# A change to a kernel

A Trainium2 kernel in raw Bass. Each change is traced through the code before it is run; then its result is given, and at the end why.

## The inputs

From the reference program:

~~~python
D_MODEL = 1024
BATCH = 1
SEQ = 1024
DEPTH = 1
N_META = 16
ATTN_WIDTH = D_MODEL // 2
SSM_WIDTH = D_MODEL - ATTN_WIDTH
N_ATTN_HEADS = 4
QK_DIM = ATTN_WIDTH // N_ATTN_HEADS // 2
V_DIM = 2 * QK_DIM
ROT_DIM = QK_DIM // 4
ROPE_THETA = 500000.0
SSM_GROUP = 16
N_SSM_GROUPS = SSM_WIDTH // SSM_GROUP
SSM_STATE = 64
D_FF = -(-8 * D_MODEL // (3 * 256)) * 256
Q_BLOCK = 128
EPS = 1e-6
QK_COLS = N_ATTN_HEADS * QK_DIM
V_COLS = N_ATTN_HEADS * V_DIM
IN_COLS = 4 * QK_COLS + V_COLS + SSM_WIDTH
_first_inputs = first_inputs
_narrow_inputs = first_inputs
MIX_WIDTH = D_MODEL
HEAD_DIM = 64
A_WIDTH = MIX_WIDTH // 2
B_WIDTH = MIX_WIDTH - A_WIDTH
A_GROUPS = A_WIDTH // HEAD_DIM
A_GROUP_DIM = A_WIDTH // A_GROUPS
B_HEADS = B_WIDTH // HEAD_DIM
CHUNK = 128
D_FF_2 = ((8 * D_MODEL // 3 + 255) // 256) * 256
COL_A_U = 0
COL_A_V = COL_A_U + A_WIDTH
COL_B_Q = COL_A_V + A_WIDTH
COL_B_K = COL_B_Q + B_WIDTH
COL_B_V = COL_B_K + B_WIDTH
COL_B_F = COL_B_V + B_WIDTH
def setup_inputs(seed=0):
    out = dict(first_inputs(seed))
    for name, value in second_inputs(seed + 1).items():
        if name != "x":
            out[name + "_2"] = value
    return out
def setup_inputs(seed=0):
    import zlib
    import numpy as np
    out = dict(_drawn_inputs(seed))
    spreads = {}
    factors = {}
    for name, (base, spread) in spreads.items():
        noise = np.random.default_rng([zlib.crc32(name.encode()), seed]).standard_normal(out[name].shape)
        drawn = base * np.exp(spread * noise) if base else spread * noise
        out[name] = __import__('jax').numpy.asarray(drawn.astype(out[name].dtype))
    for name, factor in factors.items():
        out[name] = (out[name] * factor).astype(out[name].dtype)
    return out
~~~

## The kernel

This version passes the check below. Parts that the changes do not touch are left out, as marked.

~~~python
import math
from contextlib import ExitStack
import concourse.bass as bass
from concourse import mybir
F32 = mybir.dt.float32
F32R = mybir.dt.float32r
BF16 = mybir.dt.bfloat16
I32 = mybir.dt.int32
ALU = mybir.AluOpType
ACT = mybir.ActivationFunctionType
AX = mybir.AxisListType
P = 128
D = 1024
KT_D = D // P
SEQ = 1024
NT = SEQ // P
META = 16
L1 = SEQ + META
HALF = 512
D_FF = 2816
NF = D_FF // P
NP = NF // 2
PAIR_ORDER = ((0, 0), (0, 1), (1, 0), (1, 1), (0, 2), (1, 2))
EPS = 1e-6
LN_EPS = 1e-5
TC = 8
NCH = L1 // TC
MCH = META // TC
GR = 32
HG = 16
ST = 64
GB = 4
NTAU = TC + 1
NSLOT = 12
NRAW = 4
NH1, NH2 = 4, 8
LAM_INIT = 0.8 - 0.6 * math.exp(-0.3 * 0)
NEG = -1.0e30
RSQRT_MAGIC = 0x5F3759DF
BASE = 16512
O_WH = 8192
O_RAW = O_WH + NSLOT * 4096
O_X = O_RAW + NRAW * 2048
O_H = O_X + 66560
O_FREE = O_H + 51456
O_END = 212832
def build(nc, io):
    ctx = ExitStack()
    with ctx:
        _program(nc, io, ctx)
def _program(nc, io, ctx):
    ps = ctx.enter_context(nc.psum_tensor("ps", [P, 8, 512], F32))
    sems = {}
    def sem(name):
        if name not in sems:
            sems[name] = ctx.enter_context(nc.semaphore(name))
        return sems[name]
    def at(name, shape, dt, off):
        n = 2 if dt == BF16 else 4
        for s in shape[1:]:
            n *= s
        assert off + n <= O_END, (name, off, n)
        return nc.alloc_sbuf_tensor_at(name, shape, dt, offset=BASE + off)
    def bc(ap, axis, n):
        a = ap.unsqueeze(axis)
        shape = list(a.shape)
        shape[axis] = n
        return a.broadcast_to(shape)
# ... lines 69 to 80 left out
    h_dram = [nc.dram_tensor(f"h{n}", (SEQ, D), F32, kind="Internal").ap() for n in range(3)]
    ud = nc.dram_tensor("ud", (HALF, TC, NCH), F32, kind="Internal").ap()
    yd = nc.dram_tensor("yd", (HALF, TC, NCH), F32, kind="Internal").ap()
    cd = nc.dram_tensor("cd", (NH2, SEQ), F32, kind="Internal").ap()
    def rows(ap, i):
        return ap[i * P:(i + 1) * P, :]
    met = sem("stage_met")
    count = {"n": 0}
    def meet(eng, k):
        eng.drain().then_inc(met, 1)
        eng.wait_ge(met, 3 * k)
    def chain(eng, name):
        s = sem(name)
        n = [0]
        def link(ins):
            n[0] += 1
            ins.then_inc(s, 1)
            eng.wait_ge(s, n[0])
        return link
    def rsqrt(v, link, x, out, a, b, scale, eps, factor=1.0):
        link(v.tensor_scalar(a, x, scale, eps, ALU.mult, ALU.add))
        link(v.tensor_scalar(b.bitcast(I32), a.bitcast(I32), 1, None, ALU.logical_shift_right))
        link(v.tensor_scalar(out.bitcast(I32), b.bitcast(I32), -1.0, float(RSQRT_MAGIC), ALU.mult, ALU.add))
        for n in range(3):
            link(v.tensor_tensor(b, out, out, ALU.mult))
            link(v.tensor_tensor(b, b, a, ALU.mult))
            link(v.tensor_scalar(b, b, -0.5, 1.5, ALU.mult, ALU.add))
            link(v.tensor_tensor(out, out, b, ALU.mult))
        if factor != 1.0:
            link(v.tensor_scalar(out, out, factor, None, ALU.mult))
    ROUND = 12582912.0
# ... lines 112 to 126 left out
    def unit(dram, c0):
        n0 = len(stream)
        for k in range(dram.shape[0] // P):
            stream.append(dram[k * P:(k + 1) * P, c0:c0 + 512])
        return n0
    w_in = io["w_in"][0]
    w_in2 = io["w_in_2"][0]
    U_U, U_K, U_Q, U_V = (unit(w_in, c) for c in (1536, 512, 0, 1024))
    U_GLU = unit(io["w_glu"][0], 0)
# ... lines 136 to 139 left out
    EVEN, ODD, HIGH = [0, 2, 4, 6], [1, 3, 5, 7], [8, 9, 10, 11]
# ... lines 141 to 143 left out
    before = [max([n for n in range(t) if slot[n] == slot[t]], default=-1) for t in range(len(stream))]
    raw_in = [sem(f"raw_in{j}") for j in range(NRAW)]
    w_split, w_hi, w_free = sem("w_split"), sem("w_hi"), sem("w_free")
    def sp_weights(sp, n0, n1):
        for n in range(n0, n1):
            if n >= NRAW:
                sp.wait_ge(w_split, n - NRAW + 1)
            sp.dma_start(raw[:, n % NRAW, :], stream[n]).then_inc(raw_in[n % NRAW], 16)
# ... lines 152 to 167 left out
    def three(pe, out, lhs, rhs, first, last):
        pe.matmul(out, lhs[0], rhs[0], start=first, stop=False)
        pe.matmul(out, lhs[0], rhs[1], start=False, stop=False)
        return pe.matmul(out, lhs[1], rhs[0], start=False, stop=last)
# ... lines 172 to 174 left out
    def pe_step(pe, n, work):
        if n >= 2:
            pe.wait_ge(emptied[n % 2], n // 2)
        work(3 * (n % 2)).then_inc(step_done, 1)
    def chunks_of(c0, n):
        parts = -(-n // 512)
        size = -(-n // (parts * TC)) * TC
        return [(c0 + a, min(size, n - a)) for a in range(0, n, size)]
# ... lines 183 to 217 left out
        def __init__(self, tag, tiles, src, nseg, width, gain, xs, dst, cols, factor=1.0, w=None, turn=0):
            self.turn = turn
            self.tag, self.tiles, self.src, self.nseg, self.width = tag, tiles, src, nseg, width
            self.gain, self.xs, self.dst, self.cols, self.factor = gain, xs, dst, cols, factor
            self.w = w or (lambda i: P)
            self.nk = width // P
            self.scaled, self.turned = sem(tag + "_scaled"), sem(tag + "_turned")
            self.hi, self.lo, self.sq = sem(tag + "_hi"), sem(tag + "_lo"), sem(tag + "_sq")
        def n0(self):
            return self.turn * self.tiles * self.nk // 4
        def halves(self):
            for i in range(self.tiles):
                for b in range(0, self.nk, 4):
                    yield i, b
        def act(self, act, junk, before=None):
# ... lines 233 to 248 left out
        def bank(self, n):
            return n % 6
# ... lines 251 to 295 left out
        def __init__(self, n, m, gain, res, res_dram, out_dram, turn_gain=None, xs=None, x=None, banks=None):
            self.n, self.m, self.gain, self.res = n, m, gain, res
            self.res_dram, self.out_dram = res_dram, out_dram
            self.turn_gain, self.xs, self.x, self.banks = turn_gain, xs, x, banks
            self.res_in = [sem(f"post_res{j}") for j in range(2)]
            self.sq, self.rooted, self.normed, self.h = (sem("post_" + k) for k in ("sq", "rooted", "normed", "h"))
            self.sq2, self.rooted2, self.scaled = sem("turn_h_sq"), sem("turn_h_rooted"), sem("turn_h_scaled")
            self.turned, self.hi, self.lo = sem("turn_h_turned"), sem("turn_h_hi"), sem("turn_h_lo")
        def tiles(self, i):
            return self.n * NT + i
        def sp_res(self, sp, i):
            if i == 0 and stored[0]:
                sp.wait_ge(sem("stored"), stored[0])
            if i >= 2:
                sp.wait_ge(self.h, self.tiles(i - 1))
            sp.dma_start(self.res[:, i % 2, :], rows(self.res_dram, i)).then_inc(self.res_in[i % 2], 16)
        def sp_store(self, sp, i):
            sp.wait_ge(self.h, self.tiles(i + 1))
            sp.dma_start(rows(self.out_dram, i), self.m[:, i, :]).then_inc(sem("stored"), 16)
            stored[0] += 16
        def act_sq(self, act, i):
            self.act_square(act, i, 0, self.sq)
        def act_sq2(self, act, i):
            act.wait_ge(self.h, self.tiles(i + 1))
            self.act_square(act, i, 1, self.sq2)
        def act_square(self, act, i, col, done):
            if squared:
                act.wait_ge(*squared[-1])
            squared.append((done, self.tiles(i + 1)))
            nc.scalar.activation(junk_b[:, :], self.m[:, i, :], ACT.Square, scale=1.0 / 32,
                                 accum_out=stat[:, i, col:col + 1]).then_inc(done, 1)
        def act_hi(self, act, i):
            for b in range(2):
                act.wait_ge(self.turned, 2 * self.tiles(i) + b + 1)
                src = ps[:, self.banks[i][b], :].rearrange("p (k c) -> p k c", k=4)
                nc.scalar.copy(self.x[0][:, 4 * b:4 * b + 4, i * P:(i + 1) * P], src).then_inc(self.hi, 1)
        def pool_root(self, pool, i, col, squares, rooted):
            pool.wait_ge(squares, self.tiles(i + 1))
            nc.gpsimd.tensor_scalar(tmpa[:, i, col:col + 1], stat[:, i, col:col + 1], EPS, None, ALU.add)\
                .then_inc(root_eps, 1)
            eps_added[0] += 1
            pool.wait_ge(root_eps, eps_added[0])
            nc.gpsimd.tensor_tensor(rst[:, i, col:col + 1], tmpa[:, i, col:col + 1], mhalf[:, 0:1], ALU.pow)\
                .then_inc(rooted, 1)
        def pool_root1(self, pool, i):
            self.pool_root(pool, i, 0, self.sq, self.rooted)
        def pool_root2(self, pool, i):
            self.pool_root(pool, i, 1, self.sq2, self.rooted2)
        def dve_norm(self, v, i):
            v.wait_ge(self.rooted, self.tiles(i + 1))
            v.scalar_tensor_tensor(self.m[:, i, :], self.m[:, i, :], rst[:, i, 0:1], self.gain[:, 0:D],
                                   ALU.mult, ALU.mult).then_inc(self.normed, 1)
        def dve_res(self, v, i):
            v.wait_ge(self.res_in[i % 2], 16 * (self.tiles(i) // 2 + 1))
            v.wait_ge(self.normed, self.tiles(i + 1))
            v.tensor_tensor(self.m[:, i, :], self.m[:, i, :], self.res[:, i % 2, :], ALU.add).then_inc(self.h, 1)
        def dve_scale(self, v, i):
            v.wait_ge(self.rooted2, self.tiles(i + 1))
            if self.tiles(i) >= 2:
                v.wait_ge(self.turned, 2 * self.tiles(i - 1))
            v.scalar_tensor_tensor(self.xs[:, i % 2, :], self.m[:, i, :], rst[:, i, 1:2], self.turn_gain[:, 0:D],
                                   ALU.mult, ALU.mult).then_inc(self.scaled, 1)
        def dve_lo(self, v, i):
            c = slice(i * P, (i + 1) * P)
            for b in range(2):
                k = slice(4 * b, 4 * b + 4)
                v.wait_ge(self.hi, 2 * self.tiles(i) + b + 1)
                v.tensor_tensor(self.x[1][:, k, c], ps[:, self.banks[i][b], :].rearrange("p (k c) -> p k c", k=4),
                                self.x[0][:, k, c].bitcast(F32), ALU.subtract).then_inc(self.lo, 1)
        def pe_turn(self, pe, i):
            pe.wait_ge(self.scaled, self.tiles(i + 1))
            for b in range(2):
                bank = self.banks[i][b]
                used = [2 * j + c for j in range(i + 1) for c in range(2) if self.banks[j][c] == bank and 2 * j + c < 2 * i + b]
                if used:
                    pe.wait_ge(self.lo, 2 * self.tiles(0) + used[-1] + 1)
                for k in range(4):
                    t = pe.transpose(ps[:, bank, k * P:(k + 1) * P],
                                     self.xs[:, i % 2, (4 * b + k) * P:(4 * b + k + 1) * P], ident[:, :])
                t.then_inc(self.turned, 1)
        def x_ready(self, pe, i):
            pe.wait_ge(self.lo, 2 * self.tiles(i + 1))
    stored = [0]
    loads = {}
    def load(eng, name, dst, src):
        loads[name] = loads.get(name, 0) + 16
        eng.dma_start(dst, src).then_inc(sem("in_" + name), 16)
    def loaded(eng, name, n=1):
        eng.wait_ge(sem("in_" + name), 16 * n)
    def rowb(ap):
        return ap.partition_broadcast(P)
# ... lines 387 to 399 left out
    def w1(i):
        return META if i == 0 else P
    def col1(i):
        return 0 if i == 0 else META + (i - 1) * P
# ... lines 404 to 416 left out
    def pe_plan(pe, plan, base, x, xk, between=None):
        for j, (kind, u0, m) in enumerate(plan):
            if kind in ("u", "k", "q", "q2", "k2"):
                c0, n = (META, SEQ) if kind == "q" else (0, SEQ) if kind in ("q2", "k2") else (0, L1)
                pe_step(pe, base + j, fm_work(pe, u0, 8, m, x, c0, n))
            elif kind == "v":
                pe_step(pe, base + j, tm_work(pe, u0, 8, xk, col1(m), w1(m), m == 0, m == 8))
            else:
                pe_step(pe, base + j, tm_work(pe, u0, 8, xk, m * P, P, m == 0, m == 7))
            if between:
                between(pe, j)
    x1k = [(x1h[:, k, :], x1l[:, k, :]) for k in range(KT_D)]
    def store_u(act, m):
        act.wait_ge(emptied[m % 2], m // 2 + 1)
        act.dma_start(ud[m * P:(m + 1) * P, :, :], ust[:, :, :]).then_inc(u_out[m % 2], 16)
# ... lines 432 to 457 left out
    def act_cp(out, in_, scale):
        return nc.scalar.activation(out, in_, ACT.Copy, scale=scale)
    def dve_cp(out, in_, scale):
        return nc.vector.tensor_scalar(out, in_, scale, None, ALU.mult)
# ... lines 462 to 464 left out
    HR = 8
    def sp_rope(sp):
        sp.wait_ge(rope_clear, 1)
        for n, (t, m, w, pos, step) in enumerate(rope_jobs):
            sp.wait_ge(emptied[step % 2], step // 2 + 1)
            if n >= 1:
                sp.wait_ge(rope_free, n)
            for r in (0, ST):
                sp.dma_start(rope_t[r:r + HR, 0:w], t[r + HR:r + 2 * HR, m, :]).then_inc(rope_in, 16)
                sp.dma_start(rope_t[r + HR:r + 2 * HR, 0:w], t[r:r + HR, m, :]).then_inc(rope_in, 16)
# ... lines 475 to 525 left out
    PN = {}
    def pv(name):
        if name not in PN:
            PN[name] = len(PN)
            assert len(PN) <= 38
        return par[:, PN[name], :]
# ... lines 532 to 548 left out
    def pe_ssm_params(pe):
        loaded(pe, "ssm_c", 4)
        for r, t in c_jobs:
            tr = pe.transpose(ps[:, 6 + r, t * P:(t + 1) * P], craw[:, r, t, :, :], ident[:, :])
        tr.then_inc(ssm_tr, 1)
        loaded(pe, "ssm_a", 4)
        pe.wait_ge(c_copied, 1)
        for r in range(2):
            tr = pe.transpose(ps[:, 6, r * GR:(r + 1) * GR], araw[:, r, :, :], ident[0:GR, 0:GR])
        tr.then_inc(ssm_tr, 1)
    def dve_ssm_turned(v, link):
        v.wait_ge(ssm_tr, 1)
        link(v.tensor_copy(cR[:, :, :].rearrange("p g h -> p (g h)"), ps[:, 6, :]))
        v.tensor_copy(cI[:, :, :].rearrange("p g h -> p (g h)"), ps[:, 7, :]).then_inc(c_copied, 1)
        v.wait_ge(ssm_tr, 2)
        link(v.tensor_copy(pv("are"), ps[:, 6, 0:GR]))
        link(v.tensor_copy(pv("aim"), ps[:, 6, GR:2 * GR]))
    def cmul(v, link, outr, outi, xr, xi, yr, yi, t1, t2):
        link(v.tensor_tensor(t1, xi, yi, ALU.mult))
        link(v.tensor_tensor(outr, xr, yr, ALU.mult))
        link(v.tensor_tensor(outr, outr, t1, ALU.subtract))
        link(v.tensor_tensor(t2, xi, yr, ALU.mult))
        link(v.tensor_tensor(outi, xr, yi, ALU.mult))
        link(v.tensor_tensor(outi, outi, t2, ALU.add))
    trig_in, trig_out = sem("trig_in"), sem("trig_out")
    TWO_PI_1, TWO_PI_2, TWO_PI_3 = 6.28125, 0.0019350051879882812, 3.0199159819e-07
    def act_ssm_params(act):
        act.wait_ge(trig_in, 1)
        nc.scalar.activation(pv("sin"), pv("rang"), ACT.Sin)
        nc.scalar.activation(pv("sinh"), pv("rang"), ACT.Sin, scale=0.5).then_inc(trig_out, 1)
# ... lines 579 to 656 left out
                     tab_t[:, :, 0:b], tab_t[:, :, 32:32 + b])
            n += w
        loaded(v, "ssm_d")
        link(v.tensor_tensor(dsk[:, :, :], bc(ddT[:, :], 2, HG), bc(ident[0:HG, 0:HG], 1, GR), ALU.mult))
        link(v.memset(msb[:, :, :, :], 0.0))
    NB = GR // GB
    b_f = sem("ssm_rows_built")
    b_et = sem("ssm_in_rows_built")
    b_k = sem("ssm_lags_done")
    b_kst = sem("ssm_lags_out")
    b_e = sem("ssm_in_ready")
    b_m = [sem("ssm_toeplitz0"), sem("ssm_toeplitz1")]
    b_s = sem("ssm_sums")
    b_z = sem("ssm_states_ready")
    b_y = sem("ssm_y_done")
    b_yc = sem("ssm_y_copied")
    b_yo = [sem("ssm_y_out0"), sem("ssm_y_out1")]
    yd_v = yd.rearrange("(g h) t c -> t h g c", h=HG)
    ud_v = ud.rearrange("(g h) s c -> s h g c", h=HG)
    b_sr = sem("ssm_sums_read")
    def sp_ssm(sp):
        def lags(n):
            sp.wait_ge(b_kst, n + 1)
            if n >= 2:
                sp.wait_ge(b_y, n - 1)
            for s in range(TC):
                sp.dma_start(msb[(TC - 1 - s) * HG:(TC - s) * HG, n % 2, :, s * HG:P],
                             kst[0:HG, :, 0:P - s * HG]).then_inc(b_m[n % 2], 16)
        lags(0)
        for n in range(NB):
            if n + 1 < NB:
                lags(n + 1)
            sp.wait_ge(b_yc, n + 1)
            for t in range(TC):
                sp.dma_start(yd_v[t, :, n * GB:(n + 1) * GB, :],
                             yb[t * HG:(t + 1) * HG, n % 2, :, :]).then_inc(b_yo[n % 2], 16)
    def pool_ssm(pool):
        s = sem("ssm_pool_chain")
        done = [0]
        def link(ins):
            done[0] += 1
            ins.then_inc(s, 1)
            pool.wait_ge(s, done[0])
        p = nc.gpsimd
        for n in range(NB):
            g = slice(n * GB, (n + 1) * GB)
            fa, fb, et = fA[:, n % 3], fB[:, n % 3], eT[:, n % 2]
            if n >= 3:
                pool.wait_ge(b_y, n - 2)
            if n >= 2:
                pool.wait_ge(b_k, n - 1)
            cr, ci = (bc(t[:, g, :], 2, NTAU) for t in (cR, cI))
            a, b = (bc(t[:, g, :], 3, HG) for t in (pA, pB))
            br, bi = (bc(t[:, g, :], 2, TC) for t in (bR, bI))
            ae, be = (bc(t[:, g, 0:TC], 3, HG) for t in (pA, pB))
            p.tensor_tensor(et, bi, be, ALU.mult)
            link(p.tensor_tensor(etmp[:, :, :, :], br, ae, ALU.mult))
            link(p.tensor_tensor(et, etmp[:, :, :, :], et, ALU.subtract))
            p.tensor_tensor(fa, cr, a, ALU.mult)
            link(p.tensor_tensor(ftmp[:, :, :, :], ci, b, ALU.mult))
            link(p.tensor_tensor(fa, fa, ftmp[:, :, :, :], ALU.subtract))
            p.tensor_tensor(fb, cr, b, ALU.mult)
            link(p.tensor_tensor(ftmp[:, :, :, :], ci, a, ALU.mult))
            ins = p.tensor_tensor(fb, fb, ftmp[:, :, :, :], ALU.add)
            ins.then_inc(b_et, 1)
    def dve_ssm_in(v, link, n):
        g = slice(n * GB, (n + 1) * GB)
        v.wait_ge(b_k, n + 1)
        if n >= 1:
            v.wait_ge(b_m[(n - 1) % 2], 128 * ((n - 1) // 2 + 1))
        if n >= 2:
            v.wait_ge(b_s, n - 1)
        lag = ps[0:HG, 0, :].rearrange("p (g c) -> p g c", g=GB)
        v.tensor_copy(kst[0:HG, :, HG:P], lag[:, :, HG:P])
        v.tensor_tensor(kst[0:HG, :, 0:HG], lag[:, :, 0:HG], dsk[:, g, :], ALU.add).then_inc(b_kst, 1)
        tr = ps[:, 1, :].rearrange("p (g c) -> p g c", g=GB)
        ea, eb = eA[:, n % 2], eB[:, n % 2]
        v.tensor_copy(ea[:, :, 0:ST], tr[:, :, 0:ST])
        v.tensor_scalar(ea[:, :, ST:P], tr[:, :, ST:P], -1.0, None, ALU.mult)
        v.tensor_scalar(eb[:, :, 0:ST], tr[:, :, ST:P], -1.0, None, ALU.mult)
        v.tensor_scalar(eb[:, :, ST:P], tr[:, :, 0:ST], -1.0, None, ALU.mult).then_inc(b_e, 1)
    def dve_ssm(v, link):
        dve_ssm_in(v, link, 0)
        for n in range(NB):
            g = slice(n * GB, (n + 1) * GB)
            if n + 1 < NB:
                dve_ssm_in(v, link, n + 1)
            v.wait_ge(b_s, n + 1)
            if n >= 2:
                v.wait_ge(b_y, n - 1)
            zcn, zsn = zc[:, n % 2], zs[:, n % 2]
            for h in range(2):
                gg = slice(n * GB + 2 * h, n * GB + 2 * h + 2)
                jj = slice(2 * h, 2 * h + 2)
                sa = ps[:, 2 + h, 0:2 * NCH].rearrange("p (g c) -> p g c", g=2)[:, :, 0:NCH - 1]
                sb = ps[:, 4 + h, 0:2 * NCH].rearrange("p (g c) -> p g c", g=2)[:, :, 0:NCH - 1]
                v.tensor_tensor(zin[:, jj, 1:NCH], sa, ctab[:, gg, 1:NCH], ALU.mult)
                ins = v.tensor_tensor(zsn[:, jj, 1:NCH], sb, stab[:, gg, 1:NCH], ALU.mult)
            ins.then_inc(b_sr, 1)
            v.wait_ge(b_sr, n + 1)
            link(v.tensor_tensor(zin[:, :, 1:NCH], zin[:, :, 1:NCH], zsn[:, :, 1:NCH], ALU.add))
            v.memset(zcn[:, :, 0:1], 0.0)
            for j in range(GB):
                gi = n * GB + j
                ins = v.tensor_tensor_scan(zcn[:, j, 1:NCH], pv("m8")[:, gi:gi + 1].broadcast_to([P, NCH - 1]),
                                           zin[:, j, 1:NCH], 0.0, ALU.mult, ALU.add)
            link(ins)
            link(v.scalar_tensor_tensor(zsn, zcn, -1.0, stab[:, g, :], ALU.mult, ALU.mult))
            v.tensor_tensor(zcn, zcn, ctab[:, g, :], ALU.mult).then_inc(b_z, 1)
    def act_ssm(act):
        for n in range(NB):
            act.wait_ge(b_y, n + 1)
            if n >= 2:
                act.wait_ge(b_yo[n % 2], 128 * (n // 2))
            for h in range(2):
                ins = nc.scalar.copy(yb[:, n % 2, 2 * h:2 * h + 2, :],
                                     ps[:, 6 + h, 0:2 * NCH].rearrange("p (g c) -> p g c", g=2))
            ins.then_inc(b_yc, 1)
    def pe_ssm(pe):
        def rows_in(n):
            pe.wait_ge(b_et, n + 1)
            if n >= 1:
                pe.wait_ge(b_e, n)
            for j in range(GB):
                pe.transpose(ps[:, 1, j * P:(j + 1) * P], eT[:, n % 2, j], ident[:, :])
            for j in range(GB):
                mm = pe.matmul(ps[0:HG, 0, j * P:(j + 1) * P], bm[:, n * GB + j, :],
                               fA[:, n % 3, j, 0:TC, :], start=True, stop=True)
            mm.then_inc(b_k, 1)
        def sums(n):
            pe.wait_ge(b_e, n + 1)
            if n >= 1:
                pe.wait_ge(b_sr, n)
            for which, src in ((2, eA), (4, eB)):
                for j in range(GB):
                    mm = pe.matmul(ps[:, which + j // 2, (j % 2) * NCH:(j % 2 + 1) * NCH], src[:, n % 2, j, :],
                                   us[:, n * GB + j, :], start=True, stop=True)
            mm.then_inc(b_s, 1)
        rows_in(0)
        loaded(pe, "us", TC)
        sums(0)
        rows_in(1)
        for n in range(NB):
            if n + 1 < NB:
                sums(n + 1)
            if n + 2 < NB:
                rows_in(n + 2)
            pe.wait_ge(b_z, n + 1)
            pe.wait_ge(b_m[n % 2], 128 * (n // 2 + 1))
            if n >= 1:
                pe.wait_ge(b_yc, n)
            for j in range(GB):
                out = ps[:, 6 + j // 2, (j % 2) * NCH:(j % 2 + 1) * NCH]
                pe.matmul(out, msb[:, n % 2, j, :], us[:, n * GB + j, :], start=True, stop=False)
                pe.matmul(out, fA[:, n % 3, j, 1:NTAU, :], zc[:, n % 2, j, :], start=False, stop=False)
                mm = pe.matmul(out, fB[:, n % 3, j, 1:NTAU, :], zs[:, n % 2, j, :], start=False, stop=True)
            mm.then_inc(b_y, 1)
    def load_us(eng):
        for j in range(2):
            eng.wait_ge(u_out[j], 32)
        for s in range(TC):
            load(eng, "us", us[(TC - 1 - s) * HG:(TC - s) * HG, :, :], ud_v[s])
    class Attention:
        def __init__(self, tag, q, k, v, out, heads, dv, meta, maps, ex, atb, bias=None, neglam=None):
            self.tag, self.q, self.k, self.v, self.out = tag, q, k, v, out
            self.heads, self.dv, self.meta, self.maps = heads, dv, meta, maps
            self.ex, self.atb, self.bias, self.neglam = ex, atb, bias, neglam
            if maps == 2:
                self.items = [(h, i) for h in range(heads) for i in range(NT)]
            else:
                self.items = [(h, i) for g in range(0, heads, 2) for i in range(NT) for h in (g, g + 1)]
            names = ("s0", "s1", "max0", "max1", "exp0", "exp1", "prob", "turned", "evac0", "evac1", "pv",
                     "o_out")
            self.s = {n: sem(f"{tag}_{n}") for n in names if maps == 2 or n not in ("s1", "max1", "exp1", "prob")}
            self.batches = []
            for n, (h, i) in enumerate(self.items):
                full = [(meta + t * P, P, t + (1 if meta else 0)) for t in range(i + 1)]
                tiles = full + ([(0, meta, 0)] if meta else [])
                for b in range(0, len(tiles), 4):
                    self.batches.append((n, tiles[b:b + 4]))
            self.first = {}
            for b, (n, _) in enumerate(self.batches):
                self.first.setdefault(n, b)
            self.first[len(self.items)] = len(self.batches)
            self.beside_long = {b for n in range(len(self.items)) if self.items[n][1] == NT - 3
                                for b in self.steps(n)}
        def ncols(self, i):
            return self.meta + (i + 1) * P
        def base(self, n, m):
            return 3 * m if self.maps == 2 else 2 * (n % 2)
        def score(self, n, m, c0, c1):
            b = self.base(n, m)
            return ps[:, b:b + (3 if self.maps == 2 else 2), :].rearrange("p b c -> p (b c)")[:, c0:c1]
        def obank(self, n):
            if self.maps == 2:
                return ps[:, 5 + 2 * (n % 2), 0:self.dv]
            return ps[:, 4 + n % 2, 0:self.dv]
        def tbank(self, b):
            if self.maps == 2:
                return 6 if b % 2 == 0 or b in self.beside_long else 2
            return 6 + b % 2
        def bank_free(self, pe, bank, b):
            last = [p for p in range(max(b, 0)) if self.tbank(p) == bank]
            if last:
                pe.wait_ge(self.s[f"evac{last[-1] % 2}"], last[-1] // 2 + 1)
        def steps(self, n):
            return range(self.first[n] + 1, min(self.first[n + 1] + 1, len(self.batches)))
        def pe_scores(self, pe, n):
            h, i = self.items[n]
            w = self.ncols(i)
            if w > SEQ:
                pe.wait_ge(self.s["o_out"], n - 2)
                self.bank_free(pe, 2, self.first[n - 2] + 1)
            if self.maps == 2:
                halves = [(n, m, h, self.s[f"s{m}"]) for m in range(2)]
                if n >= 1:
                    for m in range(2):
                        pe.wait_ge(self.s[f"exp{m}"], n)
            else:
                halves = [(n + m, 0, h // 2, self.s["s0"]) for m in range(2)]
                if n >= 2:
                    pe.wait_ge(self.s["max0"], n)
            for a in range(0, w, 512):
                b = min(a + 512, w)
                d0 = max(a, w - P)
                for r, (item, m, t, done) in enumerate(halves):
                    rows = slice(ST * r, ST * (r + 1))
                    pe.matmul(self.score(item, m, a, b), self.q[rows, t, i * P:(i + 1) * P],
                              self.k[rows, t, a:b], start=True, stop=True)
                for item, m, t, done in halves:
                    if d0 < b:
                        mm = pe.matmul(self.score(item, m, d0, b), identb[:, :], maskb[:, d0 - (w - P):b - (w - P)],
                                       start=False, stop=True, skip_group_check=True)
                        if b == w:
                            mm.then_inc(done, 1)
        def pe_turn(self, pe, b):
            n, tiles = self.batches[b]
            if b == self.first[n]:
                pe.wait_ge(self.s["prob" if self.maps == 2 else "exp0"], n + 1)
            self.bank_free(pe, self.tbank(b), b)
            for j, (c, w, _) in enumerate(tiles):
                t = pe.transpose(ps[0:w, self.tbank(b), j * P:(j + 1) * P], self.ex[:, n % 3, 0, c:c + w],
                                 ident[:, :])
            t.then_inc(self.s["turned"], 1)
        def pe_pv(self, pe, b):
            n, tiles = self.batches[b]
            h, i = self.items[n]
            if b == self.first[n] and n >= 2:
                pe.wait_ge(self.s["o_out"], n - 1)
            if b == self.first[n] and self.maps == 2 and i == NT - 2:
                pe.wait_ge(self.s["exp1"], n + 2)
            pe.wait_ge(self.s[f"evac{b % 2}"], b // 2 + 1)
            for j, (c, w, t) in enumerate(tiles):
                first, last = b == self.first[n] and j == 0, b == self.first[n + 1] - 1 and j == len(tiles) - 1
                mm = pe.matmul(self.obank(n), self.atb[0:w, b % 3, j, :], self.v[0:w, t, h * self.dv:(h + 1) * self.dv],
                               start=first, stop=last, skip_group_check=True)
            mm.then_inc(self.s["pv"], 1)
        def pe(self, pe):
            if self.maps == 1:
                loaded(pe, "negc0")
                for _ in range(40):
                    pe.matmul(ps[:, 7, 0:P], identb[:, :], maskb[:, :], start=True, stop=True)
            self.pe_scores(pe, 0)
            if self.maps == 2:
                self.pe_scores(pe, 1)
            self.pe_turn(pe, 0)
            for n in range(len(self.items)):
                if n + 2 < len(self.items) and (self.maps == 2 or n % 2 == 0):
                    self.pe_scores(pe, n + 2)
                for b in range(self.first[n], self.first[n + 1]):
                    if b + 1 < len(self.batches):
                        self.pe_turn(pe, b + 1)
                    self.pe_pv(pe, b)
        def evacuate(self, eng, cp, b):
            n, tiles = self.batches[b]
            eng.wait_ge(self.s["turned"], b + 1)
            if b >= 3:
                eng.wait_ge(self.s["pv"], b - 2)
            full = [t for t in tiles if t[1] == P]
            if full:
                ins = cp(self.atb[:, b % 3, 0:len(full), :],
                         ps[:, self.tbank(b), 0:len(full) * P].rearrange("p (t q) -> p t q", q=P))
            if len(full) < len(tiles):
                j, w = len(full), tiles[-1][1]
                ins = cp(self.atb[0:w, b % 3, j, :], ps[0:w, self.tbank(b), j * P:(j + 1) * P])
            ins.then_inc(self.s[f"evac{b % 2}"], 1)
        def act_exp(self, act, n):
            w = self.ncols(self.items[n][1])
            if n >= 3:
                act.wait_ge(self.s["turned"], self.first[n - 2])
            for m in range(self.maps):
                act.wait_ge(self.s[f"max{m}"], n + 1)
                src = self.score(n, m, 0, w) if self.maps == 2 else self.ex[:, n % 3, 0, 0:w]
                nc.scalar.activation(self.ex[:, n % 3, m, 0:w], src, ACT.Exp, bias=negmax[:, n % 3, m:m + 1],
                                     accum_out=psum_l[:, n % 3, m:m + 1]).then_inc(self.s[f"exp{m}"], 1)
        def act(self, act):
            self.act_exp(act, 0)
            self.act_exp(act, 1)
            if self.maps == 2:
                self.evacuate(act, nc.scalar.copy, 0)
            for n in range(len(self.items)):
                for b in self.steps(n):
                    if self.maps == 2 or b % 2 == 1:
                        self.evacuate(act, nc.scalar.copy, b)
                if n + 2 < len(self.items):
                    self.act_exp(act, n + 2)
        def dve_max(self, v, n, link):
            w = self.ncols(self.items[n][1])
            h = self.items[n][0]
            for m in range(self.maps):
                v.wait_ge(self.s[f"s{m}"], n + 1)
                if n >= 3:
                    v.wait_ge(self.s[f"exp{m}"], n - 2)
                if self.maps == 2:
                    v.tensor_reduce(negmax[:, n % 3, m:m + 1], self.score(n, m, 0, w), AX.X, ALU.max,
                                    negate=True).then_inc(self.s[f"max{m}"], 1)
                else:
                    if self.items[n][1] == 0:
                        loaded(v, f"negc{h}")
                    if n >= 3:
                        v.wait_ge(self.s["turned"], self.first[n - 2])
                    link(v.tensor_tensor_reduce(self.ex[:, n % 3, 0, 0:w], self.score(n, 0, 0, w),
                                                self.bias[:, h, 0:w], 1.0, -3.0e38, ALU.add, ALU.max,
                                                lmax[:, n % 2, 0:1]))
                    v.tensor_scalar(negmax[:, n % 3, 0:1], lmax[:, n % 2, 0:1], -1.0, None, ALU.mult)\
                        .then_inc(self.s["max0"], 1)
        def dve_prob(self, v, n, link):
            w = self.ncols(self.items[n][1])
            for m in range(2):
                v.wait_ge(self.s[f"exp{m}"], n + 1)
            link(v.reciprocal(rl[:, n % 3, 0:2], psum_l[:, n % 3, 0:2]))
            link(v.tensor_scalar(rho[:, n % 3, 0:1], psum_l[:, n % 3, 0:1], rl[:, n % 3, 1:2], self.neglam,
                                 ALU.mult, ALU.mult))
            v.scalar_tensor_tensor(self.ex[:, n % 3, 0, 0:w], self.ex[:, n % 3, 1, 0:w], rho[:, n % 3, 0:1],
                                   self.ex[:, n % 3, 0, 0:w], ALU.mult, ALU.add).then_inc(self.s["prob"], 1)
        def dve_out(self, v, n, link):
            h, i = self.items[n]
            if self.maps == 1:
                v.wait_ge(self.s["exp0"], n + 1)
                link(v.reciprocal(rl[:, n % 3, 0:1], psum_l[:, n % 3, 0:1]))
            v.wait_ge(self.s["pv"], self.first[n + 1])
            v.tensor_scalar(self.out[:, i, h * self.dv:(h + 1) * self.dv], self.obank(n), rl[:, n % 3, 0:1],
                            None, ALU.mult).then_inc(self.s["o_out"], 1)
        def dve(self, v, link):
            N = len(self.items)
            self.dve_max(v, 0, link)
            self.dve_max(v, 1, link)
            if self.maps == 2:
                self.dve_prob(v, 0, link)
            else:
                self.evacuate(v, nc.vector.tensor_copy, 0)
            for n in range(N):
                if self.maps == 2 and n + 1 < N:
                    self.dve_prob(v, n + 1, link)
                if n + 2 < N:
                    self.dve_max(v, n + 2, link)
                for b in self.steps(n):
                    if self.maps == 1 and b % 2 == 0:
                        self.evacuate(v, nc.vector.tensor_copy, b)
                self.dve_out(v, n, link)
    negmax = at("negmax", [P, 3, 2], F32, 2848)
    lmax = at("lmax", [P, 2, 2], F32, 2880)
    psum_l = at("psum_l", [P, 3, 2], F32, 2912)
    rl = at("rl", [P, 3, 2], F32, 2944)
    rho = at("rho", [P, 3, 2], F32, 2976)
    lamv = at("lamv", [P, 8], F32, 3008)
    class Mlp:
        def __init__(self, tag, turn, wg, wu, wd, x, acc):
            self.tag, self.turn, self.x, self.acc = tag, turn, x, acc
            self.wg, self.wu = (w.rearrange("(k p) (f c) -> p f k c", p=P, c=P) for w in (wg, wu))
            self.wd = wd.rearrange("(f p) n -> p f n", p=P)
            names = ("raw0", "raw1", "raw2", "ready0", "ready1", "ready2", "hi0", "hi1", "hi2", "gate", "up",
                     "down", "silu", "prod", "f_hi", "f_lo", "added")
            self.s = {n: sem(f"mlp_{n}") for n in names}
            self.total = {"down": 2 * NT + NT * NP, "added": 2 + NT * NP, "f_hi": NF, "f_lo": 1 + NF}
            for n in ("silu", "prod", "ready0", "ready1", "ready2"):
                self.total[n] = 1 + NF
            for n in ("gate", "up"):
                self.total[n] = 2 + NF
            for j in range(3):
                self.total[f"hi{j}"], self.total[f"raw{j}"] = NF, 16 * NF
            self.sh = [at(f"{tag}_w{j}h", [P, 2, D], F32R, O_WH + j * 16384) for j in range(3)]
            self.sl = [at(f"{tag}_w{j}l", [P, 2, D], F32R, O_WH + j * 16384 + 8192) for j in range(3)]
            o = O_H + 32768
            self.raw = at(f"{tag}_raw", [P, 3, D], F32, o); o += 12288
            fh = at(f"{tag}_fh", [P, 3, SEQ], F32R, o); o += 12288
            fl = at(f"{tag}_fl", [P, 2, SEQ], F32R, o); o += 8192
            fl2 = at(f"{tag}_fl2", [P, SEQ], F32R, 3328)
            self.fh = [fh[:, n, :] for n in range(3)]
            self.fl = [fl[:, 0, :], fl[:, 1, :], fl2[:, :]]
            self.f = at(f"{tag}_f", [P, SEQ], F32, o)
        def wait(self, eng, name, value):
            eng.wait_ge(self.s[name], value + self.turn * self.total[name])
        def sp_load(self, sp, f, j):
            self.wait(sp, f"ready{j}", f + 1)
            if j == 2:
                sp.dma_start(self.raw[:, 2, :], self.wd[:, bass.ds(f, 1), :].rearrange("p f n -> p (f n)"))\
                    .then_inc(self.s["raw2"], 16)
            else:
                src = (self.wg, self.wu)[j]
                sp.dma_start(self.raw[:, j, :].rearrange("p (k c) -> p k c", k=KT_D),
                             src[:, bass.ds(f, 1), :, :].rearrange("p f k c -> p (f k) c"))\
                    .then_inc(self.s[f"raw{j}"], 16)
        def sp(self, sp):
            self.sp_load(sp, 1, 2)
            with sp.Fori(1, NP) as it:
                for b, j in PAIR_ORDER:
                    self.sp_load(sp, it * 2 + b, j)
        def pool_split(self, pool, f, b, j, first=False):
            self.wait(pool, f"raw{j}", 16 * (f + 1))
            if not first:
                if j == 2:
                    self.wait(pool, "down", self.pair_done)
                else:
                    self.wait(pool, ("gate", "up")[j], f + 1)
            nc.gpsimd.tensor_tensor(self.sh[j][:, b, :], self.raw[:, j, :],
                                    ones[:, 0:1].broadcast_to([P, D]), ALU.mult).then_inc(self.s[f"hi{j}"], 1)
            self.wait(pool, f"hi{j}", f + 1)
            nc.gpsimd.tensor_tensor(self.sl[j][:, b, :], self.raw[:, j, :],
                                    self.sh[j][:, b, :].bitcast(F32), ALU.subtract)\
                .then_inc(self.s[f"ready{j}"], 1)
        def pool_credit(self, pool):
            for j in range(3):
                pool.sem_inc(self.s[f"ready{j}"], 1)
        def pool(self, pool):
            for b, j in ((1, 0), (1, 1), (0, 2), (1, 2)):
                self.pool_split(pool, b, b, j, True)
            with pool.Fori(1, NP) as it:
                self.pair_done = (it + 2) * NT
                for b, j in PAIR_ORDER:
                    self.pool_split(pool, it * 2 + b, b, j)
        def raw_over(self, sp):
            for j in range(2):
                sp.wait_ge(self.s[f"ready{j}"], (self.turn + 1) * self.total[f"ready{j}"])
        def acc_done(self, eng, i):
            self.wait(eng, "added", 2 + NT * (NP - 1) + i + 1)
        def pe_in(self, pe, f, b, j, name, freed):
            self.wait(pe, f"ready{j}", f + 2)
            self.wait(pe, freed, f + 1)
            for k in range(KT_D):
                w = (self.sh[j][:, b, k * P:(k + 1) * P], self.sl[j][:, b, k * P:(k + 1) * P])
                for h in range(2):
                    c = slice(h * HALF, (h + 1) * HALF)
                    mm = three(pe, ps[:, 2 * j + h, :], w, (self.x[0][:, k, c], self.x[1][:, k, c]),
                               k == 0, k == KT_D - 1)
            mm.then_inc(self.s[name], 1)
        def pe_down_tile(self, pe, p, q, i):
            if i == 0:
                self.wait(pe, "ready2", 2 * p + 3)
                self.wait(pe, "f_lo", 2 * p + 3)
            self.wait(pe, "added", NT * p + i + 1)
            c = slice(i * P, (i + 1) * P)
            for h in range(2):
                n = slice(h * HALF, (h + 1) * HALF)
                for b in range(2):
                    x = (2 * q + b) % 3
                    mm = three(pe, ps[:, 4 + 2 * (i % 2) + h, :], (self.fh[x][:, c], self.fl[x][:, c]),
                               (self.sh[2][:, b, n], self.sl[2][:, b, n]), b == 0, b == 1)
            mm.then_inc(self.s["down"], 1)
        def pe_down(self, pe, p, q):
            for i in range(NT):
                self.pe_down_tile(pe, p, q, i)
        def pe_half(self, pe, j, h):
            c = slice(h * HALF, (h + 1) * HALF)
            for k in range(KT_D):
                w = (self.sh[j][:, 0, k * P:(k + 1) * P], self.sl[j][:, 0, k * P:(k + 1) * P])
                mm = three(pe, ps[:, 2 * j + h, :], w, (self.x[0][:, k, c], self.x[1][:, k, c]),
                           k == 0, k == KT_D - 1)
            return mm
        def pe_first(self, pe, turns, out_emptied):
            turns.pe_turn(pe, 4)
            self.wait(pe, "ready1", 2)
            self.wait(pe, "prod", 1)
            turns.x_ready(pe, 3)
            self.pe_half(pe, 1, 0)
            turns.pe_turn(pe, 5)
            out_emptied(pe)
            self.wait(pe, "ready0", 2)
            self.wait(pe, "silu", 1)
            self.pe_half(pe, 0, 0)
            turns.pe_turn(pe, 6)
            turns.pe_turn(pe, 7)
            turns.x_ready(pe, 7)
            self.pe_half(pe, 1, 1).then_inc(self.s["up"], 1)
            self.pe_half(pe, 0, 1).then_inc(self.s["gate"], 1)
        def pe_hidden(self, pe, f, b):
            self.pe_in(pe, f, b, 0, "gate", "silu")
            self.pe_in(pe, f, b, 1, "up", "prod")
# ... lines 1145 to 1161 left out
        def act_hidden(self, act, f, p, c):
            self.wait(act, "gate", f + 3)
            self.wait(act, "f_lo", f + 1)
            nc.scalar.activation(self.f[:, :], ps[:, 0:2, :].rearrange("p b c -> p (b c)"), ACT.Silu)\
                .then_inc(self.s["silu"], 1)
            self.wait(act, "prod", f + 2)
            self.wait(act, "down", (p + 1 + c % 2) * NT)
            nc.scalar.copy(self.fh[c % 3], self.f[:, :]).then_inc(self.s["f_hi"], 1)
        def act_credit(self, act):
            act.sem_inc(self.s["silu"], 1)
        def act(self, act):
            with act.Fori(0, 3) as it:
                for c in range(6):
                    self.act_hidden(act, it * 6 + c, it * 3 + c // 2, c)
            for f in range(18, NF):
                self.act_hidden(act, f, f // 2, f - 18)
        def dve_prod(self, v, f):
            self.wait(v, "up", f + 3)
            self.wait(v, "silu", f + 2)
            v.tensor_tensor(self.f[:, :], self.f[:, :], ps[:, 2:4, :].rearrange("p b c -> p (b c)"),
                            ALU.mult).then_inc(self.s["prod"], 1)
        def dve_low(self, v, f, c):
            self.wait(v, "f_hi", f + 1)
            v.tensor_tensor(self.fl[c % 3], self.f[:, :], self.fh[c % 3].bitcast(F32), ALU.subtract)\
                .then_inc(self.s["f_lo"], 1)
        def dve_add(self, v, p, i):
            self.wait(v, "down", NT * p + i + 1 + 2 * NT)
            b = 4 + 2 * (i % 2)
            v.tensor_tensor(self.acc[:, i, :], self.acc[:, i, :],
                            ps[:, b:b + 2, :].rearrange("p b c -> p (b c)"), ALU.add)\
                .then_inc(self.s["added"], 1)
        def dve_pair(self, v, f, p, c):
            self.dve_prod(v, f + 2)
            self.dve_add(v, p, 0)
            self.dve_low(v, f + 2, c + 2)
            for i in range(1, NT):
                self.dve_add(v, p, i)
            self.dve_prod(v, f + 3)
            self.dve_low(v, f + 3, c + 3)
        def dve_credit(self, v):
            v.sem_inc(self.s["prod"], 1)
            v.sem_inc(self.s["f_lo"], 1)
            v.sem_inc(self.s["added"], 2)
        def dve(self, v, link):
            for f in range(2):
                self.dve_prod(v, f)
                self.dve_low(v, f, f)
                if f == 0:
                    v.wait_ge(sem("stored"), 16 * NT * (1 + 2 * self.turn))
                    link(v.memset(self.acc[:, :, :], 0.0))
            with v.Fori(0, 3) as it:
                for q in range(3):
                    self.dve_pair(v, it * 6 + 2 * q, it * 3 + q, 2 * q)
            self.dve_pair(v, 18, 9, 0)
# ... lines 1216 to 1332 left out
    def out_emptied(base):
        def wait(eng):
            for n in (base + 2 * NT - 2, base + 2 * NT - 1):
                eng.wait_ge(emptied[n % 2], n // 2 + 1)
        return wait
    half = sem("mix_half")
    def dve_out_sum(v, base, scale, h, i):
        n = base + h * NT + i
        bank = 3 * (n % 2)
        dst = hbuf[:, i, h * HALF:(h + 1) * HALF]
        v.wait_ge(half, h * NT + i + 1)
        v.scalar_tensor_tensor(dst, ps[:, bank + 1, :], scale(i), dst, ALU.mult, ALU.add)\
            .then_inc(emptied[n % 2], 1)
    def act_out_half(act, base, h, i):
        n = base + h * NT + i
        act.wait_ge(step_done, n + 1)
        nc.scalar.copy(hbuf[:, i, h * HALF:(h + 1) * HALF], ps[:, 3 * (n % 2), :]).then_inc(half, 1)
    def act_beside_out(act, n, base, empty):
        for i in range(NT + 3):
            if i < NT:
                empty(i)
                step = base + NT + i
                act.wait_ge(emptied[step % 2], step // 2 + 1)
                post[n].act_sq(act, i)
            if 0 <= i - 3:
                post[n].act_hi(act, i - 3)
            if 0 <= i - 1 < NT:
                post[n].act_sq2(act, i - 1)
# ... lines 1361 to 1373 left out
    def pool_beside_out(pool, n, mlp):
        mlp.pool_credit(pool)
        first = len(stream) if n else N_BLOCK1
        pool.wait_ge(w_free, first - 8)
        mlp.pool_split(pool, 0, 0, 0, True)
        mlp.pool_split(pool, 0, 0, 1, True)
        for i in range(NT + 1):
            if i < NT:
                post[n].pool_root1(pool, i)
            if i >= 1:
                post[n].pool_root2(pool, i - 1)
        pool.wait_ge(w_free, first)
    def sp_beside_out(sp, n, mlp):
        for j in (0, 1):
            mlp.sp_load(sp, 0, j)
        for i in range(2):
            post[n].sp_res(sp, i)
        mlp.sp_load(sp, 0, 2)
        for j in (0, 1):
            mlp.sp_load(sp, 1, j)
        for i in range(NT):
            post[n].sp_store(sp, i)
            if i + 2 < NT:
                post[n].sp_res(sp, i + 2)
    K = {n: i + 1 for i, n in enumerate((
        "turn1", "in1", "ssm", "att1", "turn_o", "glu", "split_y", "qkv2", "att2", "turn_b", "turn_a"))}
    def col(ap):
        return ap.rearrange("(m p) -> p m", p=P)
# ... lines 1402 to 1425 left out
    def empty_out2(eng, cp, h, i):
        n = OUT2_0 + h * NT + i
        eng.wait_ge(step_done, n + 1)
        cp(hbuf[:, i, h * HALF:(h + 1) * HALF], ps[:, 3 * (n % 2), :], 1.0).then_inc(emptied[n % 2], 1)
    def sp_gating_params(sp):
        with nc.allow_non_contiguous_dma("short rows"):
            load(sp, "wf", wfr[:, :, :], w_in2[:, 2560:2568].rearrange("(k p) c -> p k c", p=P))
            load(sp, "wf", bfc[:, 0:1], io["b_forget_2"].rearrange("a h -> h a"))
            load(sp, "wf", bsT[:, :], io["b_spatial_2"][0].rearrange("g t -> t g"))
        for g in range(8):
            load(sp, "wsp", wsp[:, g, :], io["w_spatial_2"][0, g])
        load(sp, "keep", keepm[:, :], io["c_keep"])
        load(sp, "lng", lng[:, :], rowb(io["ln_v_gain_2"][0]))
        load(sp, "lng", lnb[:, :], rowb(io["ln_v_bias_2"][0]))
# ... lines 1440 to 1518 left out
        def done():
            k[0] += 1
            meet(pe, k[0])
# ... lines 1522 to 1544 left out
        def turn_0(pe, i):
            if i == NT - 2:
                post[1].pe_turn(pe, 0)
# ... lines 1548 to 1551 left out
        def forget(pe):
            pe.wait_ge(f_w, 1)
            for h in range(2):
                for c in range(KT_D):
                    cc = slice(h * HALF, (h + 1) * HALF)
                    mm = three(pe, ps[:, 6 + h, :], (wfh[:, c, :], wfl[:, c, :]), (xh[:, c, cc], xl[:, c, cc]),
                               c == 0, c == KT_D - 1)
            mm.then_inc(f_mm, 1)
            loaded(pe, "wsp", 8)
            for g in range(8):
                t = pe.transpose(ps[:, 1 + g // 4, (g % 4) * P:(g % 4 + 1) * P], wsp[:, g, :], ident[:, :])
            t.then_inc(ws_tr, 1)
# ... lines 1564 to 1597 left out
        def done():
            k[0] += 1
            meet(act, k[0])
# ... lines 1601 to 1606 left out
        def wait_x(eng, i):
            if i == 0:
                loaded(eng, "x0")
            if i == 1:
                loaded(eng, "x", NT)
# ... lines 1612 to 1653 left out
        def load_gains(n):
            load(act, "gb_b", gb_b[:, :], rowb(post_gain[n]))
            if n < 3:
                load(act, "gb_c", gb_c[:, :], rowb(turn_gain[n]))
# ... lines 1658 to 1664 left out
        def gelu(j):
            n = PLAN2_0 + j
            act.wait_ge(step_done, n + 1)
            dst = av if j < NT else au
            nc.scalar.activation(dst[:, j % NT, :], ps[:, 3 * (n % 2), :], ACT.Gelu).then_inc(emptied[n % 2], 1)
# ... lines 1670 to 1717 left out
        def done():
            k[0] += 1
            meet(v, k[0])
# ... lines 1721 to 1846 left out
ROT_DIM = ST // 4
ROPE_THETA = 500000.0
# ... lines 1849 to 1867 left out
NAMES = """x meta pre_mix_g w_in lambda_q1 lambda_k1 lambda_q2 lambda_k2 subln_g a_re a_im log_dt b_re b_im c_re
# ... lines 1869 to 1871 left out
def kernel(**inputs):
# ... lines 1873 to 1878 left out
    io = {n: nc.dram_tensor(f"in_{n}", a.shape, mybir.dt.from_np(a.dtype), kind="ExternalInput").ap()
          for n, a in arrays.items()}
    io["out"] = nc.dram_tensor("out_0", (1, SEQ, D), F32, kind="ExternalOutput").ap()
    build(nc, io)
    r = run_bass_kernel_spmd(nc, [{f"in_{n}": a for n, a in arrays.items()}], core_ids=[0])
    return r.results[0]["out_0"]
~~~

## The check

Each version is built for the chip and then run in the instruction-level simulator with its race detector on. The run must end, and the outputs must be finite and agree with the reference within bounds. A version can fail by a data race, a semaphore race, a deadlock, NaN or inf, wrong values, a read of memory that it has not written, or a refusal by the build. The simulator fills memory that was never written with NaN and refuses most reads of bytes that still belong to an earlier tile. The race detector takes semaphore waits and drains, with what follows from them, as order. Queue order serves between TensorE's matmuls and transposes, except in the row-tile case below; on another engine it does not order a compute instruction's write after an earlier compute instruction's read, whatever the distance. It also counts as data races, when nothing orders them, two engines on one PSUM bank and 32-partition quadrant, reads included; two matmuls from different row tiles of one tiling mode into one bank and quadrant; and two Pool instructions in which different Q7 cores both read or both write the same 16 partitions, the cores being counted from each operand's start partition. A wait on an engine's compute instruction covers its earlier compute instructions. Most reads of SBUF or PSUM bytes last written under another tensor's name are refused, padding included.

## Change 1, to the kernel above

~~~diff
--- before.py
+++ after.py
@@ -824,7 +824,7 @@
             if maps == 2:
                 self.items = [(h, i) for h in range(heads) for i in range(NT)]
             else:
-                self.items = [(h, i) for g in range(0, heads, 2) for i in range(NT) for h in (g, g + 1)]
+                self.items = [(h, i) for g in range(0, heads, 2) for i in reversed(range(NT)) for h in (g, g + 1)]
             names = ("s0", "s1", "max0", "max1", "exp0", "exp1", "prob", "turned", "evac0", "evac1", "pv",
                      "o_out")
             self.s = {n: sem(f"{tag}_{n}") for n in names if maps == 2 or n not in ("s1", "max1", "exp1", "prob")}
~~~

### Trace

1. One hunk in `Attention.__init__`. For `maps != 2`, the item list within each head pair now runs i = 7..0 instead of 0..7, with h still alternating g, g+1. This alters `self.items`, and from it `batches`, `first`, `beside_long` and every wait count computed from `first`. Touched by index: score banks 0-3, obanks 4-5, transpose banks 6-7, `ex`, `atb`, `negmax`, `self.bias`, and the semaphores s0, max0, exp0, turned, evac0/1, pv, o_out and `in_negc{h}`. No shape or buffer changes.

2. Item numbers. `D_MODEL` gives 8 heads of 64 in the second block and NT is 8, so there are 64 items. Before: n=0 is (0,0), n=1 is (1,0), n=14 is (0,7), n=15 is (1,7). After: n=0 is (0,7), n=1 is (1,7), n=2 is (0,6), n=14 is (0,0), n=15 is (1,0), n=16 is (2,7). With meta 0, i=7 has eight tiles, so two batches; i=3..0 have one each. Thus first[0]=0, first[1]=2, first[2]=4, first[3]=6.

3. Do the starting trips deadlock? PE: scores(0) covers items 0 and 1; turn 0 waits exp0>=1. DVE: `dve_max` 0 and 1, then evacuates batch 0. ACT: exp 0, exp 1. At n=0 PE issues scores(2) after max0>=2, turn 1, pv 0 (evac0>=1), turn 2 (exp0>=2 and evac0>=1 for bank 6), pv 1 (evac1>=1). DVE does max(2), evacuates batch 2 (turned>=3), then waits pv>=2. ACT evacuates batch 1, then exp(2) on max0>=3. All are met.

4. Next trip: DVE max(3) waits exp0>=1 and turned>=first[1]=2, both past. PE turn 3, pv 2, turn 4 (exp0>=3, supplied at the end of ACT's n=0), pv 3. DVE evacuates batch 4 on turned>=5. No cycle appears.

5. Middle and end: at the step from i=4 (two batches) to i=3 (one), `steps(n)` still covers batches first[n]+1 to first[n+1], and parity goes by global b, with DVE taking even and ACT odd. For the last item, `min(..., len(self.batches))` ends the range. At n=15 to 16 the width rises from 128 to 1024, while `act_exp` and `dve_max` bound `ex` reuse by turned>=first[n-2]. Slot reuse is counted by item, not by width, so this holds.

6. Score banks: at most 1024 columns is two banks, 2*(n%2). The branch `if w > SEQ` is not entered at w=1024. `beside_long` is consulted only in the maps==2 arm of `tbank`. Neither is disturbed.

7. Does any line depend on i=0 being first for its head? `dve_max` has `if self.items[n][1] == 0: loaded(v, f"negc{h}")`, directly before `tensor_tensor_reduce` reads `self.bias[:, h, 0:w]`. Before, each head's first item had i=0, so this wait preceded all reads of its bias. Now it comes at n=14 for head 0 and n=15 for head 1.

8. Head 0: PE begins with `loaded(pe, "negc0")`, then scores(0) increments s0, and DVE waits s0>=1. That transitively orders the negc0 load before the read at n=0. Head 0 is closed.

9. Head 1: at n=1 DVE waits s0>=2 and reads `self.bias[:, 1, 0:1024]`. PE's chain holds only negc0. The semaphore `in_negc1` is distinct, and its wait is reached only at n=15, after seven unguarded items (n=1,3,..,13). The Trainium skill's DMA page states that a DMA's data has landed only once its full completion count arrives, and that two DMAs through one queue are not ordered. So negc0's arrival says nothing of negc1.

10. The same hole recurs for heads 2 and 3 at n=16 and 17, and for heads 4-7 later. The issuer of the `negc` loads and parts of `dve` and `act` are left out; no printed line waits for `negc1` before n=1, and the placement of a wait per head at i==0 shows that this is where completion is taken.

11. Weighing: semaphore counts and slots hold, so no hang is expected. The unguarded DVE read against the DMA write of bias head 1 is a race on every schedule, as nothing printed orders it. A stale or unwritten read could follow if the load is late, but that depends on timing. The forecast is a data race at the second item of the second attention.

Verdict before the run: it fails with a data race (chance of passing: 6 in 100).

### Result

The version failed with a data race.

~~~text
RaceCondition: Single-core race (core 0)
READ(negc_182) without proper synchronization with prior op WRITE(negc_182) that updates in_negc1 to 16, but this READ only waited on in_negc1 >= 0. The prior op is SDMA packets on HWDGE queue of Activation (qActDynamicHW) engines 0,1,2,3,4,5,6,7,8,9,10,11,12,13,14,15 (#47 on engine 0).
Prior Instruction I-12141 : ACT DMACopy out=[dt.float32@negc_182_set+1024:[[8192, 128], [1, 1024]]] in=[dt.float32@cd_set+1024:[[0, 128], [1, 1024]]] queue=qActDynamicHW mode=Copy oob_is_err=True cce_op=AluOpType.bypass single_packet=False ant_dge_precooked=True  update:S[in_negc1]+=16
Current Instruction I-14817 : DVE TENSOR_TENSOR_REDUCE_ADD_MAX wait:S[att2_s0]>=2 out=[dt.float32@ex2_184_set+1024:[[3072, 128], [1, 1024]], dt.float32@lmax_106_set+2:[[4, 128], [1, 1]]] in=[dt.float32@ps_set+1024:[[4096, 128], [1, 1024]], dt.float32@negc_182_set+1024:[[8192, 128], [1, 1024]], -300000000000000000000000000000000000000, 1] isa_opcode=174 verify=True op_name=TENSOR_TENSOR_REDUCE_ADD_MAX rd1_en=True subdim=0 shape=CustomDveShape.TTSS imm2=0.0 row=2 perf_max=0 stateful=False 
~~~

## Trying a fix

Step 9 found this fault. I-14817 is `dve_max` at n=1, since `S[att2_s0]>=2` is n+1; its `negc_182` offset 1024 is head 1. I-12141 is that head's load, raising `in_negc1` to 16. The wait must move to each head's new first item, i = `NT - 1`.

~~~diff
--- before.py
+++ after.py
@@ -972,5 +972,5 @@
                                     negate=True).then_inc(self.s[f"max{m}"], 1)
                 else:
-                    if self.items[n][1] == 0:
+                    if self.items[n][1] == NT - 1:
                         loaded(v, f"negc{h}")
                     if n >= 3:
~~~

Each of the eight heads now takes its `in_negc` wait at i=7, before its first and widest bias read; later items follow on the same engine. The wait comes earlier, so a load issued late by a left-out line could block the DVE, but all eight biases have their own rows and were likely issued before the stage. The remaining counts go by item or batch and were traced as sound; a left-out consumer relying on ascending i is the smaller risk. Chance of passing: 90 in 100.

The patched version passed the check.

The pass confirms that the wait at i = `NT - 1` orders every bias read in the reversed list; it was not run on a chip. It cures the fault and gives up nothing of the change. "The wait must move" is too strong: an unconditional `loaded(v, f"negc{h}")` also precedes each first read. The forecast's placing of the loads rests on left-out lines.

## Why change 1 failed

A one-time completion wait protects only the reads that follow it, so it must come at or before the first item that reads the buffer. In the passing kernel i ran upward, so i==0 was each head's first item, and later reads stood behind it on the Vector queue. That the data has landed only once the full completion count arrives comes from the Trainium skill's DMA page, which step 9 cites. A chip could read stale bias if the load is late.

The trace in hindsight. The forecast was right: steps 7 and 9 decided it. Step 2 takes meta as 0 for this attention, whose construction is not printed; the message's width of 1024 at i=7 fits it. Step 10 infers that no left-out line waits for `negc1` in time; the message settles that for head 1. Heads 2 to 7 are not reported separately, but they share the guard, which the patched version moves for all heads. Its pass, in the same item order, agrees with the deadlock and slot checks in steps 3 to 6. The wait again falls at n=0, 1, 16, 17 and so on, the item numbers it had in the passing kernel, so the forecast's risk of blocking on a late load was not new against that kernel.

To carry over. When a change reorders a work list, look for one-time waits keyed to an index value such as i==0, and check for each buffer that its DMA wait still comes before the first item that reads it.
